# A change to a kernel

A Trainium2 kernel in Tile. Each change is traced through the code before it is run; then its result is given, and at the end why.

## The inputs

From the reference program:

~~~python
D_MODEL = 1024
BATCH = 1
SEQ = 1024
DEPTH = 1
DEC_BATCH = 8
DEC_SEQ = 4
PAST_LEN = 1024
PAGE_SIZE = 128
CHUNK = 128
A_GROUPS = 4
A_GROUP_DIM = 128
A_WIDTH = A_GROUPS * A_GROUP_DIM
HEAD_DIM = 64
KV_HEADS = 4
DIL_PAIRS = ((128, 1), (512, 4), (2048, 16))
N_DIL = len(DIL_PAIRS)
Q_HEADS = N_DIL * KV_HEADS
Q_W = Q_HEADS * HEAD_DIM
KV_W = KV_HEADS * HEAD_DIM
BAND = 128
MAX_WINDOW = 2048
C_WIDTH = 512
CONV_W = 3
D_FF = -(-(8 * D_MODEL) // (3 * 256)) * 256
EPS = 1e-6
SPLIT_SIZES = (A_WIDTH, A_WIDTH, Q_W, KV_W, KV_W, C_WIDTH, C_WIDTH, C_WIDTH, D_MODEL, D_MODEL, D_MODEL)
SPLIT_IDX = tuple(sum(SPLIT_SIZES[:i + 1]) for i in range(len(SPLIT_SIZES) - 1))
IN_W = sum(SPLIT_SIZES)
kernel_name = 'hybrid_gated_gmlp_dilated_conv_decoder_step'
_drawn_inputs = setup_inputs
def setup_inputs(seed: int = 0) -> dict:
    key = jax.random.key(seed)
    ks = jax.random.split(key, 24)
    f32 = jnp.float32
    def nrm(i, shape, scale):
        return jax.random.normal(ks[i], shape, f32) * scale
    win = min(MAX_WINDOW, PAST_LEN)
    return {
        'x_prompt': nrm(0, (BATCH, SEQ, D_MODEL), 1.0),
        'x_sample': nrm(1, (DEC_BATCH, DEC_SEQ, D_MODEL), 1.0),
        'cache_k_win': nrm(2, (DEPTH, DEC_BATCH, win, KV_HEADS, HEAD_DIM), 1.0),
        'cache_v_win': nrm(3, (DEPTH, DEC_BATCH, win, KV_HEADS, HEAD_DIM), 1.0),
        'state_conv': nrm(4, (DEPTH, DEC_BATCH, CONV_W - 1, C_WIDTH), 1.0),
        'g_pre_mix': 1.0 + nrm(5, (DEPTH, D_MODEL), 0.02),
        'g_post_mix': 1.0 + nrm(6, (DEPTH, D_MODEL), 0.02),
        'g_pre_ffn': 1.0 + nrm(7, (DEPTH, D_MODEL), 0.02),
        'g_post_ffn': 1.0 + nrm(8, (DEPTH, D_MODEL), 0.02),
        'w_in': nrm(9, (DEPTH, D_MODEL, IN_W), D_MODEL ** -0.5),
        'a_ln_g': 1.0 + nrm(10, (DEPTH, A_WIDTH), 0.02),
        'a_ln_b': nrm(11, (DEPTH, A_WIDTH), 0.02),
        'a_ws': nrm(12, (DEPTH, A_GROUPS, CHUNK, CHUNK), CHUNK ** -0.5),
        'a_bs': 1.0 + nrm(13, (DEPTH, A_GROUPS, CHUNK), 0.02),
        'c_conv_w': nrm(14, (DEPTH, CONV_W, C_WIDTH), CONV_W ** -0.5),
        'c_conv_b': nrm(15, (DEPTH, C_WIDTH), 0.02),
        'w_br_a': nrm(16, (DEPTH, A_WIDTH, D_MODEL), A_WIDTH ** -0.5),
        'w_br_b': nrm(17, (DEPTH, KV_W, D_MODEL), KV_W ** -0.5),
        'w_br_c': nrm(18, (DEPTH, C_WIDTH, D_MODEL), C_WIDTH ** -0.5),
        'b_gate': nrm(19, (DEPTH, 3 * D_MODEL), 0.02),
        'w_o': nrm(20, (DEPTH, D_MODEL, D_MODEL), D_MODEL ** -0.5),
        'w_ff_gate': nrm(21, (DEPTH, D_MODEL, D_FF), D_MODEL ** -0.5),
        'w_ff_up': nrm(22, (DEPTH, D_MODEL, D_FF), D_MODEL ** -0.5),
        'w_ff_down': nrm(23, (DEPTH, D_FF, D_MODEL), D_FF ** -0.5),
    }
def setup_inputs(seed=0):
    import zlib
    import numpy as np
    out = dict(_drawn_inputs(seed))
    spreads = {}
    factors = {'g_post_mix': 3.324,
     'g_pre_ffn': 3.443,
     'g_post_ffn': 56.138,
     'a_ln_g': 19.941,
     'a_ln_b': 20.26,
     'a_bs': 6.192,
     'c_conv_b': 4.378,
     'b_gate': 8.0}
    for name, (base, spread) in spreads.items():
        noise = np.random.default_rng([zlib.crc32(name.encode()), seed]).standard_normal(out[name].shape)
        drawn = base * np.exp(spread * noise) if base else spread * noise
        out[name] = jnp.asarray(drawn.astype(out[name].dtype))
    for name, factor in factors.items():
        out[name] = (out[name] * factor).astype(out[name].dtype)
    return out
~~~

## The kernel

This version passes the check below. Parts that the changes do not touch are left out, as marked.

~~~python
from contextlib import ExitStack, nullcontext
from itertools import chain
import concourse.bass as bass
import concourse.tile as tile
from concourse import mybir
from concourse._compat import with_exitstack
F32 = mybir.dt.float32
F32R = mybir.dt.float32r
AF = mybir.ActivationFunctionType
ALU = mybir.AluOpType
AX = mybir.AxisListType
P = 128
D = 1024
KD = D // P
TP = 1024
TS = 32
T = TP + TS
NB = 3
BW = T // NB
PB = (BW, BW, TP - 2 * BW)
LW = BW
QW = T // 4
QP = 288
H = 64
NKV = 4
AW = 512
FF = 2816
NF = FF // P
DIL = (1, 4, 16)
EPS = 1e-6
NEG = -1.0e30
REFETCH = 4
NKS = 672
SLOPES = [[2.0 ** (-8.0 * (g * NKV + h + 1) / 12.0) * DIL[g] for h in range(NKV)] for g in range(3)]
U_K, U_UA, U_Q, U_C, U_G = 0, 2, 6, 12, 24
U_BA, U_BC, U_BB = 48, 52, 56
U_O, U_FF = 58, 66
N_UNITS = U_FF + 2 * NF
NP = NF // 2
NC = (NP + 1) // 2
def _unit_order():
    n = [(u, False) for u in range(U_G)]
    n[U_UA + 1] = (U_UA + 1, True)
    n += [(u, False) for u in (U_G, U_G + 1, )]
    n += [(U_BA, False), (U_BB, False), (U_BA + 1, False), (U_BA + 2, False), (U_BB + 1, False), (U_BA + 3, False)]
    n += [(u, False) for u in range(U_BC, U_BC + 4)]
    n += [(U_O + f, f >= REFETCH) for f in range(KD)]
    n += [(U_O + f, False) for f in range(REFETCH)] * 3
    return n
@with_exitstack
def tile_decoder_step(ctx: ExitStack, tc: tile.TileContext, i, o):
    nc = tc.nc
    SB, PS = bass.MemoryType.SB, bass.MemoryType.PSUM
    cp = ctx.enter_context(tc.tile_pool(name="cp", bufs=1))
    up = ctx.enter_context(tc.tile_pool(name="up", bufs=32))
    wp = ctx.enter_context(tc.tile_pool(name="wp", bufs=3))
    sp = ctx.enter_context(tc.tile_pool(name="sp", bufs=2))
    front = ExitStack()
    vp = front.enter_context(tc.tile_pool(name="vp", bufs=3))
    banked = ExitStack()
    pp = banked.enter_context(tc.tile_pool(name="pp", bufs=2, space=PS))
    dp = ctx.enter_context(tc.tile_pool(name="dp", bufs=1, space=bass.MemoryType.DRAM))
    serial = [0]
    def nm(s):
        serial[0] += 1
        return f"{s}_{serial[0]}"
    def U(dt=F32, w=T):
        return up.tile([P, w], dt, tag="U", name=nm("U"))
    def V(dt=F32):
        return vp.tile([P, T], dt, tag="V", name=nm("V"))
    banks = {"mm": 2, "s": 4, "t": 1, "o": 1}
    turn = [0]
    def psum(tag=None):
        if tag is None:
            turn[0] += 1
            tag = ("mm", "s", "s")[turn[0] % 3]
        return pp.tile([P, 512], F32, tag=tag, name=nm(tag), bufs=banks[tag])
    def norm_bank():
        return psum("t")
    def const(name, shape, src=None, dt=F32):
        t = cp.tile(shape, dt, tag=name, name=name)
        if src is not None:
            fill(t, src)
        return t
    def small(shape, tag, bufs=2, dt=F32):
        return sp.tile(shape, dt, tag=tag, name=nm(tag), bufs=bufs)
    def tmp(tag="ta"):
        return small([P, 2 * QW], tag, 3)
    def claim(*tiles):
        for t in tiles:
            nc.gpsimd.memset(t[:, :1].bitcast(F32), 0.0)
    def split(x, hi, lo, eng=None):
        nc.scalar.copy(hi, x)
        (eng or nc.vector).tensor_tensor(out=lo, in0=x, in1=hi.bitcast(F32), op=ALU.subtract)
    as_written = [False]
    def matmul(*a, **k):
        ins = nc.tensor.matmul(*a, **k)
        return tc.keep_in_program_order(ins) if as_written[0] else ins
    def mm3(out, w, x, start, stop, onto=False):
        matmul(out, w[0], x[0], start=start, stop=False, skip_group_check=onto)
        matmul(out, w[0], x[1], start=False, stop=False, skip_group_check=onto)
        matmul(out, w[1], x[0], start=False, stop=stop, skip_group_check=onto)
    order = _unit_order()
    ready, fetched, pace = [], [0], [None]
    def load(n):
        raw = wp.tile([P, 1024], F32, tag="wr", name=nm("wr"), bufs=3)
        pace[0] = nc.sync.dma_start(out=raw, in_=i["w"][n])
        return raw
    def fill(out, in_):
        with tc.issue_after(pace[0].ins):
            nc.sync.dma_start(out=out, in_=in_)
    def fetch(n, spare=False, raw=None):
        raw = raw or load(n)
        if spare:
            kept = U_O <= n < U_O + REFETCH + 2
            hi, lo = (V(F32R) if kept else U(F32R))[:, :1024], (V(F32R) if n == U_O + REFETCH else U(F32R))[:, :1024]
        else:
            hi = wp.tile([P, 1024], F32R, tag="wh", name=nm("wh"), bufs=3)
            lo = wp.tile([P, 1024], F32R, tag="wl", name=nm("wl"), bufs=3)
        split(raw, hi, lo)
        return hi, lo
    def ahead(n):
        while len(ready) < n and fetched[0] < len(order):
            m, spare = order[fetched[0]]
            ready.append((m, fetch(m, spare)))
            fetched[0] += 1
    def unit(n, more=1):
        ahead(1 + more)
        m, halves = ready.pop(0)
        assert m == n, (m, n)
        return halves
    def bs(b):
        return slice(b * BW, (b + 1) * BW)
# ... lines 134 to 137 left out
    last = nc.scalar.activation(small([P, 12], "r4")[:, :4], ones[:, :4], AF.Square)
    def rstd(*sums, out=None, soon=True):
        w = sums[0].shape[-1]
        n = w // 32
        ps = norm_bank()
        with tc.high_priority() if soon else nullcontext():
            for q, s in enumerate(sums):
                matmul(ps[:, :w], ones, s, start=q == 0, stop=q == len(sums) - 1)
        t = tmp("tb")[:, :w]
        nc.vector.transpose(t, ps[:, :w])
        r = small([P, 12], "r4")[:, :n]
# ... lines 149 to 158 left out
    G_PM, G_QM, G_PF, G_QF, V_BG, V_CW, V_CB = 0, 8, 16, 24, 32, 56, 68
    def vec(off):
        return vecs[:, off : off + 1]
    h_hi = [U(F32R) for _ in range(KD)]
    h_lo = [U(F32R) for _ in range(KD)]
    def load_blk(src, parts=1, ts=None):
        ts = ts or [U() for _ in range(3)]
        for q in range(3):
            n = min(3, KD - 3 * q)
            step = n if parts == 1 else 1
            for c in range(0, n, step):
                nc.sync.dma_start(
                    out=ts[q][:, c * BW : (c + step) * BW], in_=src[:, 3 * q + c : 3 * q + c + step, :]
                )
        return ts
    def blk(ts, k):
        return ts[k // 3][:, (k % 3) * BW : (k % 3 + 1) * BW]
    def first_sums(xt):
        sums = []
        for q in range(2):
            ssum = small([P, LW], "ssum", 3)[:, :BW]
            for k in range(4 * q, 4 * q + 4):
                sq = ssum if k % 4 == 0 else tmp()[:, :BW]
                nc.scalar.activation(sq, blk(xt, k), AF.Square)
                if k % 4:
                    nc.vector.tensor_add(ssum, ssum, sq)
            sums.append(ssum)
        return sums
    def proj(w, b, ps):
        for k in range(KD):
            c = slice(k * P, (k + 1) * P)
            mm3(
                ps[:, :BW],
                (w[0][:, c], w[1][:, c]),
                (h_hi[k][:, bs(b)], h_lo[k][:, bs(b)]),
                k == 0,
                k == KD - 1,
            )
# ... lines 197 to 199 left out
    after = [last.ins]
    def then(f, *args):
        with tc.issue_after(after[0]):
            return f(*args)
    def scale_in(xt, k0, k1):
        for k in range(k0, k1):
            x, hi, lo = blk(xt, k), h_hi[k][:, bs(0)], h_lo[k][:, bs(0)]
            with tc.issue_after(after[0]):
                last = nc.scalar.activation(hi, x, AF.Copy, scale=vec(G_PM + k))
            after[0] = last.ins
            nc.vector.scalar_tensor_tensor(
                out=lo, in0=x, scalar=vec(G_PM + k), in1=hi.bitcast(F32), op0=ALU.mult, op1=ALU.subtract
            )
    def rows_norm(b, xt):
        rstd(*then(first_sums, xt), out=rb[:, bs(b)], soon=False)
    h_dram = dp.tile([P, KD, T], F32, tag="h_dram", name="h_dram")
    def normed(b, xt):
        for k in range(KD):
            x = blk(xt, k)
            nc.vector.scalar_tensor_tensor(
                out=x, in0=x, scalar=vec(G_PM + k), in1=rb[:, bs(b)], op0=ALU.mult, op1=ALU.mult
            )
            split(x, h_hi[k][:, bs(b)], h_lo[k][:, bs(b)])
# ... lines 223 to 230 left out
    raw = [wp.tile([P, 1024], F32, tag="wr", name=nm("wr"), bufs=3)]
# ... lines 232 to 237 left out
    w4 = [[wp.tile([P, 1024], F32R, tag=t, name=nm(t), bufs=3) for t in ("wh", "wl")]]
# ... lines 239 to 247 left out
    for b in range(NB):
        pss = [psum() for _ in range(4)]
        for f in range(2):
            proj(w4[f], b, pss[f])
# ... lines 252 to 258 left out
        for f in range(4):
            dst, ps = (kT[f] if f < 2 else uT[f - 2])[:, bs(b)], pss[f][:, :BW]
            if b == 0:
                nc.vector.tensor_tensor(out=dst, in0=ps, in1=rb[:, bs(0)], op=ALU.mult)
                ps = dst
            elif f < 2:
# ... lines 265 to 270 left out
    HV = (AW + 256) // 2
    def wv_half(c):
        wv = []
        for k2 in range(KD // 2):
            raw = wp.tile([P, 1024], F32, tag="wr", name=nm("wr"), bufs=3)
            nc.sync.dma_start(out=raw[:, : 2 * HV], in_=i["wv"][c, k2])
            hi, lo = U(F32R), U(F32R)
            split(raw[:, : 2 * HV], hi[:, : 2 * HV], lo[:, : 2 * HV])
            for q in range(2):
                wv.append((hi[:, q * HV : (q + 1) * HV], lo[:, q * HV : (q + 1) * HV]))
        return wv
    hs = wp.tile([P, 1024], F32R, tag="wh", name=nm("wh"), bufs=3)
# ... lines 283 to 289 left out
    v_dram = dp.tile([TP, 256], F32, tag="v_dram", name="v_dram")
    v_smp = const("v_smp", [TS, 256])
    gv = [U(F32, 1024) for _ in range(5)]
    def gvt(n):
        return gv[n // 2][:, (n % 2) * AW : (n % 2 + 1) * AW]
    mv = const("mv", [P, 9, 2])
    nc.vector.memset(mv, 1.0)
    def va_stats(n, rows):
        st = small([P, 6], "bst")
        nc.vector.bn_stats(out=st[:rows], in_=gvt(n)[:rows])
        nc.vector.bn_aggr(out=mv[:rows, n, :], in_=st[:rows])
# ... lines 301 to 356 left out
        fill=0.0,
# ... lines 358 to 365 left out
        fill=0.0,
# ... lines 367 to 389 left out
    outs = dp.tile([10, P, T], F32, tag="outs", name="outs")
# ... lines 391 to 404 left out
        ps = psum("s")
# ... lines 406 to 415 left out
    st_dram = dp.tile([TP, 3, 8], F32, tag="st_dram", name="st_dram")
    oT = [[None, None] for _ in range(3)]
    def regroup(dst, ps, g, b):
        d, n0, n = DIL[g], b * BW, PB[b]
        nc.vector.tensor_scalar(
            out=dst[:, :TP].rearrange("p (c a) -> p c a", c=d)[:, :, n0 // d : (n0 + n) // d],
            in0=ps[:, :n].rearrange("p (a c) -> p c a", c=d),
            scalar1=H ** -0.5,
            scalar2=None,
            op0=ALU.mult,
        )
# ... lines 427 to 446 left out
    for g in range(3):
# ... lines 448 to 475 left out
        for hp in range(2):
# ... lines 477 to 503 left out
            for n in range(8):
# ... lines 505 to 508 left out
                if n % 2 == 0:
                    pss = [psum("s"), psum("s")]
                pt = tmp()[:, :512].rearrange("p (h k) -> p h k", h=2)
                nmax = small([P, 2], "nmax", 4)
                for h in range(2):
                    hs_ = slice(h * 64, (h + 1) * 64)
                    ps = pss[h][:, (n % 2) * 256 : (n % 2) * 256 + nk * P]
                    nc.tensor.matmul(
                        ps,
                        qT[hs_, n * P : (n + 1) * P],
                        kg[hp][hs_, k0 : k0 + nk * P],
                        start=True,
                        stop=True,
                    )
                    nc.vector.tensor_tensor_reduce(
# ... lines 524 to 527 left out
                        scalar=-3.0e38,
                        op0=ALU.add,
                        op1=ALU.max,
                        accum_out=stg[:, n, hp * 2 + h : hp * 2 + h + 1],
                    )
                nc.vector.tensor_scalar(
                    out=nmax, in0=stg[:, n, hp * 2 : hp * 2 + 2], scalar1=-1.0, scalar2=None, op0=ALU.mult
                )
                for h in range(2):
# ... lines 537 to 543 left out
                    )
                tp = psum("t")
                for h in range(2):
                    for c in range(nk):
                        at = (h * nk + c) * P
                        last = nc.tensor.transpose(tp[:, at : at + P], pt[:, h, c * P : (c + 1) * P], ident)
                pT = tmp("tb")
                nc.vector.tensor_copy(pT[:, : 2 * nk * P], tp[:, : 2 * nk * P])
                late.append((n, nk, pT))
                if n % 2 and n > 1:
                    with tc.issue_after(last.ins):
                        for _ in range(2):
# ... lines 556 to 574 left out
    def sample_set(se):
        hp, bg = se // 2, se % 2
        msk = U()
        fill(msk[:, :NKS], i["maskS"][se])
        kv = [U() for _ in range(5)]
        for q in range(5):
            fill(kv[q][:, :1024], i["kv"][hp, bg, q])
        if se == 0:
            fill(hmask, i["hmask"])
        for _ in range(3):
            yield
        pa, pb = psum("s"), psum("s")
        rows = [slice(32 * j, 32 * j + 32) for j in range(4)]
        qb = [qs[:, hp, bg * 4 + j, :] for j in range(4)]
        for j, r in enumerate(rows):
            nc.tensor.matmul(
                pa[r, :512], qb[j], kv[j // 2][:, (j % 2) * 512 : (j % 2 + 1) * 512], start=True, stop=True
            )
        for j, r in enumerate(rows):
            nc.tensor.matmul(pb[r, :P], qb[j], kv[2][:, j * P : (j + 1) * P], start=True, stop=True)
        for j, r in enumerate(rows):
            nc.tensor.matmul(pb[r, P : P + TS], qb[j], kS[:, hp, :], start=True, stop=True)
        s = msk
        m0 = small([P, 1], "m0")
        m = stS[:, 0, se : se + 1]
        nc.vector.tensor_tensor_reduce(
            out=s[:, :512], in0=pa, in1=msk[:, :512], scale=1.0, scalar=-3.0e38,
            op0=ALU.add, op1=ALU.max, accum_out=m0,
        )
        nc.vector.tensor_tensor_reduce(
            out=s[:, 512:NKS], in0=pb[:, :160], in1=msk[:, 512:NKS], scale=1.0, scalar=m0,
            op0=ALU.add, op1=ALU.max, accum_out=m,
        )
        nm_ = small([P, 1], "nms")
        nc.vector.tensor_scalar(out=nm_, in0=m, scalar1=-1.0, scalar2=None, op0=ALU.mult)
        nc.scalar.activation(
            s[:, :NKS], s[:, :NKS], AF.Exp, bias=nm_, accum_out=stS[:, 1, se : se + 1]
        )
        yield
        pT = U()
        tp = psum("t")
        for c in range(4):
            nc.tensor.transpose(tp[:, c * P : (c + 1) * P], s[:, c * P : (c + 1) * P], ident)
        nc.vector.tensor_copy(pT[:, :512], tp)
        tp = psum("t")
        nc.tensor.transpose(tp[:, :P], s[:, 512:640], ident)
        nc.tensor.transpose(tp[:TS, P : 2 * P], s[:, 640:NKS], ident)
        nc.vector.tensor_copy(pT[:, 512:640], tp[:, :P])
        nc.vector.tensor_copy(pT[:TS, 640:768], tp[:TS, P : 2 * P])
        yield
        po = psum("o")
        for c in range(5):
            for j, r in enumerate(rows):
                m = j * 5 + c + 4
                vc = kv[2 + m // 8][:, (m % 8) * P : (m % 8 + 1) * P]
                nc.tensor.matmul(
                    po[r, :P], pT[:, c * P + 32 * j : c * P + 32 * j + 32], vc,
                    start=c == 0, stop=False,
                )
        for j, r in enumerate(rows):
            nc.tensor.matmul(
                po[r, :P], pT[:TS, 640 + 32 * j : 640 + 32 * j + 32], v_smp[:, hp * P : (hp + 1) * P],
                start=False, stop=True,
            )
        nc.scalar.copy(oS[:, se, :], po[:, :P])
        yield
    def branch_in(o0, nk, xs):
        ts = [U() for _ in range(nk)]
        for k, t in enumerate(ts):
            fill(t, outs[o0 + k])
        for t in ts:
            yield
            xs.append((U(F32R), U(F32R)))
            split(t, *xs[-1])
    def mix_groups():
# ... lines 650 to 666 left out
        for g in range(3):
            dst = den if g == 0 else dtmp
            nc.vector.tensor_tensor(out=dst, in0=rw[:, :, g * 4 : g * 4 + 4], in1=dn[g], op=ALU.mult)
            if g:
                nc.vector.tensor_add(den, den, dtmp)
        nc.vector.reciprocal(den, den)
        for g in range(3):
            s = rw[:, :, g * 4 : g * 4 + 4]
            nc.vector.tensor_tensor(out=s, in0=s, in1=den, op=ALU.mult)
        yield
        yield
        rT = U(F32R, TP)[:12], U(F32R, TP)[:12]
        for half in range(2):
            tp = psum("t")
            for n in range(4):
                nc.tensor.transpose(tp[:12, n * P : (n + 1) * P], rw[:, half * 4 + n, :], ident)
# ... lines 683 to 686 left out
        for hp in range(2):
            for g in range(3):
                for half in range(2):
                    ps = psum("s")
                    for q in range(2):
                        nc.tensor.matmul(
# ... lines 693 to 703 left out
                    if g == 0:
                        nc.vector.tensor_tensor(out=dst, in0=ps, in1=oT[0][hp][:, half * 512 : (half + 1) * 512], op=ALU.mult)
                    else:
                        t5 = tmp("tb")[:, :512]
                        nc.vector.tensor_tensor(
                            out=t5.rearrange("p (a c) -> p a c", c=d), in0=psv, in1=src, op=ALU.mult
                        )
                        nc.vector.tensor_add(dst, dst, t5)
                yield
            nc.scalar.dma_start(out=outs[4 + hp][:, :TP], in_=ob[hp][:, :TP])
    def sample_sum():
        tp = psum("t")
        nc.tensor.transpose(tp[:4, :P], stS[:, 0, :], ident)
        nc.tensor.transpose(tp[:4, P : 2 * P], stS[:, 1, :], ident)
        sT = tmp()[:4, : 2 * P]
        nc.vector.tensor_copy(sT, tp[:4, : 2 * P])
        mv4 = sT[:, :P].rearrange("p (j g x) -> p j g x", j=4, x=8)
# ... lines 721 to 724 left out
        nc.vector.tensor_tensor(out=mxs, in0=mxs, in1=mv4[:, :, 2, :], op=ALU.max)
        ws = tmp()[:4, :P]
        nc.vector.memset(ws, 0.0)
        wv4 = ws.rearrange("p (j g x) -> p j g x", j=4, x=8)
        for g in range(3):
            nc.vector.tensor_tensor(out=wv4[:, :, g, :], in0=mv4[:, :, g, :], in1=mxs, op=ALU.subtract)
        nc.scalar.activation(ws, ws, AF.Exp)
        dsum = small([4, 4, 8], "dsum", 1)
        dt2 = small([4, 4, 8], "dt2", 1)
        for g in range(3):
            dst = dsum if g == 0 else dt2
            nc.vector.tensor_tensor(out=dst, in0=wv4[:, :, g, :], in1=dv4[:, :, g, :], op=ALU.mult)
            if g:
                nc.vector.tensor_add(dsum, dsum, dt2)
        nc.vector.reciprocal(dsum, dsum)
        for g in range(3):
            nc.vector.tensor_tensor(out=wv4[:, :, g, :], in0=wv4[:, :, g, :], in1=dsum, op=ALU.mult)
        yield
        tp = psum("t")
        nc.tensor.transpose(tp[:, :4], ws, ident[:4, :4])
        rS = small([P, 4], "rS", 1)
        nc.vector.tensor_copy(rS, tp[:, :4])
        for hp in range(2):
            yield
            ps = psum("t")
            for bg in range(2):
                se = hp * 2 + bg
                nc.vector.scalar_tensor_tensor(
                    out=oS[:, se, :], in0=oS[:, se, :], scalar=rS[:, se : se + 1], in1=hmask, op0=ALU.mult, op1=ALU.mult
                )
                nc.tensor.matmul(ps[:, bg * 16 : bg * 16 + 16], oS[:, se, :], selS, start=True, stop=True)
            obs = small([P, TS], "obs")
            nc.scalar.copy(obs, ps[:, :TS])
            nc.scalar.dma_start(out=outs[4 + hp][:, TP:], in_=obs)
    cst = const("cst", [P, 4, 8, 2], i["cst"])
    convo = const("convo", [P, 4, 18])
    def conv(f, z, yb):
        zs = small([P, 8, 6], "zs")
        nc.vector.tensor_copy(zs[:, :, 0:2], cst[:, f])
        nc.vector.tensor_copy(zs[:, :, 2:6], z[:, TP:].rearrange("p (b t) -> p b t", t=4))
        nc.vector.tensor_copy(convo[:, f, 0:2], z[:, TP - 2 : TP])
        nc.vector.tensor_copy(convo[:, f, 2:18].rearrange("p (b t) -> p b t", t=2), zs[:, :, 4:6])
        yield
        y = V()
        cw = [vec(V_CW + 3 * f + t) for t in range(3)]
        cb_ = vec(V_CB + f)
        nc.vector.tensor_scalar(
            out=y[:, :TP], in0=z[:, :TP], scalar1=cw[2], scalar2=cb_, op0=ALU.mult, op1=ALU.add
        )
        ys = y[:, TP:].rearrange("p (b t) -> p b t", t=4)
        nc.vector.tensor_scalar(
            out=ys, in0=zs[:, :, 2:6], scalar1=cw[2], scalar2=cb_, op0=ALU.mult, op1=ALU.add
        )
        for s in (1, 2):
            nc.vector.scalar_tensor_tensor(
                out=y[:, s:TP], in0=z[:, : TP - s], scalar=cw[2 - s], in1=y[:, s:TP], op0=ALU.mult, op1=ALU.add
            )
            nc.vector.scalar_tensor_tensor(
                out=ys, in0=zs[:, :, 2 - s : 6 - s], scalar=cw[2 - s], in1=ys, op0=ALU.mult, op1=ALU.add
            )
            yield
        nc.vector.tensor_mul(y, y, yb)
        nc.scalar.dma_start(out=outs[6 + f], in_=y)
        if f == 3:
            nc.scalar.dma_start(out=o["conv"], in_=convo)
        yield
    attn = chain(mix_groups(), *(sample_set(se) for se in range(4)), sample_sum())
    taps = iter(())
    def tick():
        next(taps, None)
        next(attn, None)
    sets = [[None] * 8, [None] * 8]
    def qs_(q):
        return slice(q * QW, (q + 1) * QW)
    def put(n, x, s):
        hi, lo = U(F32R), U(F32R)
        split(x, hi, lo)
        sets[s][n] = [(hi[:, qs_(k)], lo[:, qs_(k)]) for k in range(4)]
    def halves(s, b11, b21, b12, b22):
        def sub(out, a, b):
            nc.vector.tensor_tensor(out=out, in0=a, in1=b, op=ALU.subtract)
        sub(b12, b12, b11)
        sub(b22, b22, b12)
        yield
        sub(b11, b22, b11)
        sub(b21, b21, b22)
        put(2, b22, s)
        yield
        put(3, b11, s)
        put(4, b12, s)
        yield
        put(5, b21, s)
        yield
    turns, wx = {"wr": 0, "wh": 0, "wl": 0}, None
    def ring(tag, dt=F32R):
        turns[tag] += wx is not None
        if turns[tag] % 4 == 1:
            return wx.tile([P, 1024], dt, tag=tag + "x", name=nm(tag), bufs=1)
        return wp.tile([P, 1024], dt, tag=tag, name=nm(tag), bufs=3)
    def pair():
        return pf.tile([P, 1024], F32, tag="pair", name=nm("pair"), bufs=4)
    def raw_unit(n):
        t = ring("wr", F32)
        pace[0] = nc.sync.dma_start(out=t, in_=i["w"][n])
        return t
    def halved(n0, n1, spare):
        r0, r1 = raw_unit(n0), raw_unit(n1)
        a, b = slice(0, 512), slice(512, 1024)
        out = {}
        def parts(n, x, tiles, c):
            hi, lo = tiles[0][:, c], tiles[1][:, c]
            split(x, hi, lo)
            out[n] = hi, lo
        def total(out, x, y, op):
            nc.vector.tensor_tensor(out=out, in0=x, in1=y, op=op)
        t = ring("wh"), ring("wl")
        parts(0, r0[:, a], t, a)
        s1 = tmp("tb")[:, :512]
        total(s1, r1[:, a], r1[:, b], ALU.add)
        total(r1[:, a], r0[:, a], r1[:, a], ALU.subtract)
        total(r0[:, a], s1, r0[:, a], ALU.subtract)
        parts(2, r0[:, a], t, b)
        t = ring("wh"), ring("wl")
        parts(1, r0[:, b], t, a)
        parts(3, r1[:, a], t, b)
        total(r0[:, b], r0[:, b], r0[:, a], ALU.subtract)
        h1 = spare(F32R)
        split(s1, h1[:, a], h1[:, b])
        out[4] = h1[:, a], h1[:, b]
        t = ring("wh"), ring("wl")
        parts(5, r1[:, b], t, a)
        parts(6, r0[:, b], t, b)
        return out
    def banks_for(ss):
        return psum() if len(ss) == 1 else pair()
    def product(ps, w, n, ss, start=True):
        for e, s in enumerate(ss):
            out = ps[:, e * 512 : e * 512 + QW]
            for k in range(4):
                c = slice(k * P, (k + 1) * P)
                mm3(out, (w[n][0][:, c], w[n][1][:, c]), sets[s][n][k], start and k == 0, k == 3, onto=not start)
    def by_set(x, ss):
        return x.rearrange("p (s h t) -> p s h t", s=2, h=2)[:, ss[0] : ss[0] + len(ss)]
    beside = [iter(())]
    def seven(w, ss, c11, c22, c21, c12):
        n = len(ss)
        def view(ps):
            return ps.rearrange("p (s t) -> p s t", s=n)[:, :, :QW]
        def e(tag):
            return tmp(tag).rearrange("p (s t) -> p s t", s=2)[:, :n]
        def add(out, ps, y):
            nc.vector.tensor_tensor(out=out, in0=view(ps), in1=y, op=ALU.add)
        p1, u2, u3 = e("ta"), e("tb"), e("ta")
        A, B = banks_for(ss), banks_for(ss)
        product(A, w, 0, ss)
        nc.scalar.copy(p1, view(A))
        next(beside[0], None)
        product(B, w, 2, ss)
        add(u2, B, p1)
        next(beside[0], None)
        product(A, w, 1, ss, start=False)
        c11(view(A))
        next(beside[0], None)
        C, E = banks_for(ss), banks_for(ss)
        product(C, w, 3, ss)
        add(u3, C, u2)
        product(E, w, 4, ss)
        t22 = c22(None)
        t22 = e("tb") if t22 is None else t22
        add(t22, E, u3)
        c22(t22)
        product(C, w, 5, ss, start=False)
        c21(view(C), u2)
        product(E, w, 6, ss, start=False)
        c12(view(E), u2, t22)
    def left(gen):
        for _ in gen:
            pass
    def quarters(s):
        ts = []
        for q in (2 * s, 2 * s + 1):
            for c in range(2):
                t = (V if q == 2 and c else U)()
                fill(t.rearrange("p (f t) -> p f t", f=4), h_dram[:, 4 * c : 4 * c + 4, qs_(q)])
                ts.append(t)
        return ts
    others = iter(())
    for f in range(4):
        z, yb = U(), U()
        for q, dst in enumerate((z, yb)):
            w = unit(U_C + 3 * f + q)
            for b in range(NB):
                ps = psum("mm")
                proj(w, b, ps)
                nc.scalar.copy(dst[:, bs(b)], ps[:, :BW])
                tick()
                if f == 3:
                    next(others, None)
        w = unit(U_C + 3 * f + 2)
        for b in range(NB):
            ps = psum("mm")
            proj(w, b, ps)
            nc.vector.tensor_tensor(out=z[:, bs(b)], in0=ps[:, :BW], in1=z[:, bs(b)], op=ALU.mult)
            tick()
        left(taps)
        taps = conv(f, z, yb)
        if f == 2:
            left(attn)
            others = halves(0, *quarters(0))
    left(others)
    sig_dram = dp.tile([24, P, T], F32, tag="sig_dram", name="sig_dram")
    def bias_of(u):
        return vec(V_BG + (u if u < 8 else u + 8 if u < 16 else u - 8))
    def sigmoid(out, ps, u):
        nc.scalar.activation(out, ps, AF.Sigmoid, bias=bias_of(u))
    for s in range(2):
        even, odd = qs_(2 * s), qs_(2 * s + 1)
        sets[s][0] = [(h_hi[k][:, even], h_lo[k][:, even]) for k in range(4)]
        sets[s][1] = [(h_hi[k][:, even], h_lo[k][:, even]) for k in range(4, KD)]
        sets[s][6] = [(h_hi[k][:, odd], h_lo[k][:, odd]) for k in range(4, KD)]
    as_written[0] = True
    for u in range(2):
        sig, w = V(), unit(U_G + u)
        for b in range(NB):
            ps = psum()
            proj(w, b, ps)
            sigmoid(sig[:, bs(b)], ps[:, :BW], u)
            if u == 0 and b == 0:
                left(taps)
                others = halves(1, *quarters(1))
            next(others, None)
        nc.scalar.dma_start(out=sig_dram[u], in_=sig)
    left(others)
    banked.close()
    mid = ExitStack()
    pf = mid.enter_context(tc.tile_pool(name="pf0", bufs=4, space=PS, reuse_waits="tile"))
    def gates(w, u, ss, a0, a1):
        v0, v1 = by_set(a0, ss), by_set(a1, ss)
        def add(out, ps, u2, u):
            nc.vector.tensor_tensor(out=out, in0=ps, in1=u2, op=ALU.add)
            sigmoid(out, out, u)
        def c22(t):
            if t is not None:
                sigmoid(t, t, u + 1)
            return v1[:, :, 1]
        seven(
            w, ss, lambda ps: sigmoid(v0[:, :, 0], ps, u), c22,
            lambda ps, u2: add(v1[:, :, 0], ps, u2, u + 1),
            lambda ps, u2, t: add(v0[:, :, 1], ps, u2, u),
        )
    for u in range(2, 24, 2):
        w = halved(U_G + u, U_G + u + 1, V)
        a0, a1 = V(), V()
        gates(w, u, (0, 1), a0, a1)
        nc.scalar.dma_start(out=sig_dram[u], in_=a0)
        nc.scalar.dma_start(out=sig_dram[u + 1], in_=a1)
    mid.close()
    banked = ExitStack()
    pp = banked.enter_context(tc.tile_pool(name="pp1", bufs=2, space=PS, reuse_waits="tile"))
    mg = []
    def gated(u):
        sig = V()
        fill(sig, sig_dram[u])
        return sig
    def merge(j, ts, sig, w, xs, first=False):
        ps = psum()[:, : ts.stop - ts.start]
        nk = len(xs)
        for k in range(nk):
            c = ((j % (KD // nk)) * nk + k) * P
            mm3(
                ps, (w[0][:, c : c + P], w[1][:, c : c + P]), (xs[k][0][:, ts], xs[k][1][:, ts]),
                k == 0, k == nk - 1,
            )
        dst, s = mg[j][:, ts], sig[:, ts]
        nc.vector.tensor_tensor(out=dst if first else s, in0=ps, in1=s, op=ALU.mult)
        if not first:
            nc.vector.tensor_add(dst, dst, s)
    xs_a, xs_b, xs_c = [], [], []
    coming = chain(branch_in(0, 4, xs_a), branch_in(4, 2, xs_b), branch_in(6, 4, xs_c))
    for _ in range(7):
        next(coming)
    for j in range(KD):
        sig_a, sig_b = gated(j), gated(16 + j)
        if j % 2 == 0:
            wa = unit(U_BA + j // 2)
        if j % 4 == 0:
            wb = unit(U_BB + j // 4)
        mg.append(U())
        for b in range(NB):
            merge(j, bs(b), sig_a, wa, xs_a, True)
        for b in range(NB):
            merge(j, bs(b), sig_b, wb, xs_b)
        next(coming, None)
    left(coming)
    def qblk(ts, k):
        return ts[k // 4][:, (k % 4) * QW : (k % 4 + 1) * QW]
    mx_hi, mx_lo = ([[U(F32R), U(F32R)] for _ in range(4)] for _ in range(2))
    for j in range(KD):
        sig = gated(8 + j)
        if j % 2 == 0:
            wbr = unit(U_BC + j // 2)
        if j < KD - 1:
            for b in range(NB):
                merge(j, bs(b), sig, wbr, xs_c)
        for q in range(4):
            if j == KD - 1:
                merge(j, qs_(q), sig, wbr, xs_c)
            split(mg[j][:, qs_(q)], qblk(mx_hi[q], j), qblk(mx_lo[q], j))
    x1_dram = dp.tile([P, KD, T], F32, tag="x1_dram", name="x1_dram")
    mixes, held, squares = [None] * 4, [], [None]
    def wo_mm(q, f0, f1):
        if f0 == 0:
            mixes[q] = [U(), U()], [U(), U()], tmp("tb")
            first = qblk(mixes[q - 1][0] if q else mx_hi[0], 0)[:, :1].bitcast(F32)
            for t in (*mixes[q][0], *mixes[q][1]):
                nc.scalar.copy(t[:, :1], first)
            for c in range(2):
                nc.sync.dma_start(out=mixes[q][1][c], in_=i["xQ"][q, c])
        mix, _, ssum = mixes[q]
        for f in range(f0, f1):
            if q == 0 or f < REFETCH:
                w = unit(U_O + f)
                if f >= REFETCH:
                    held.append(w)
            else:
                w = held[f - REFETCH]
            ps = psum()[:, :QW]
            for k in range(KD):
                c = slice(k * P, (k + 1) * P)
                mm3(ps, (w[0][:, c], w[1][:, c]), (qblk(mx_hi[q], k), qblk(mx_lo[q], k)), k == 0, k == KD - 1)
            nc.scalar.activation(qblk(mix, f), ps, AF.Copy, scale=vec(G_QM + f))
            if f % 2 == 0:
                squares[0] = tmp() if f else ssum
            sq = squares[0]
            nc.scalar.activation(sq[:, f % 2 * QW : (f % 2 + 1) * QW], ps, AF.Square)
            if f % 2 and f > 1:
                nc.vector.tensor_add(ssum, ssum, sq)
    def folded(s):
        nc.vector.tensor_add(s[:, :QW], s[:, :QW], s[:, QW:])
        return s[:, :QP]
    def by_token(x, r):
        v = x.rearrange("p (f t) -> p f t", f=4)
        nc.vector.tensor_tensor(out=v, in0=v, in1=r[:, :QW].unsqueeze(1).to_broadcast([P, 4, QW]), op=ALU.mult)
    def wo_norm(q):
        mix, x, ssum = mixes[q]
# ... lines 1070 to 1072 left out
        for c in range(2):
            by_token(mix[c], r)
            nc.vector.tensor_add(mix[c], mix[c], x[c])
            for h in range(2):
                sq = tmp() if s2 else tmp("tb")
                nc.scalar.activation(sq, mix[c][:, 2 * h * QW : 2 * (h + 1) * QW], AF.Square)
                if s2:
# ... lines 1080 to 1091 left out
        for c in range(2):
            v = x[c].rearrange("p (f t) -> p f t", f=4)
            nc.vector.tensor_tensor(
                out=v, in0=mix[c].rearrange("p (f t) -> p f t", f=4),
                in1=r[:, :QW].unsqueeze(1).to_broadcast([P, 4, QW]), op=ALU.mult,
            )
            for f in range(4 * c, 4 * c + 4):
# ... lines 1099 to 1101 left out
    def part(*gens):
        for g in gens:
            if next(g, 1) is None:
                return
    t_dram = dp.tile([7, NC, P, T], F32, tag="t_dram", name="t_dram")
    def gate_up(f, w, ss, a):
        av = by_set(a, ss)
        def up(ps, u2):
            t = tmp("ta").rearrange("p (s t) -> p s t", s=2)[:, : len(ss)]
            nc.vector.tensor_tensor(out=t, in0=ps, in1=u2, op=ALU.add)
            nc.vector.tensor_tensor(out=av[:, :, 0], in0=t, in1=av[:, :, 0], op=ALU.mult)
        def gate(ps, u2, t22):
            nc.vector.tensor_tensor(out=av[:, :, 1], in0=ps, in1=u2, op=ALU.add)
            nc.scalar.activation(av[:, :, 1], av[:, :, 1], AF.Silu)
            nc.vector.tensor_tensor(out=av[:, :, 1], in0=t22, in1=av[:, :, 1], op=ALU.mult)
        seven(w, ss, lambda ps: nc.scalar.activation(av[:, :, 0], ps, AF.Silu), lambda t: None, up, gate)
    def spill(f, a):
        p, v = f // 2, by_set(a, (0, 1))
        def out(n, x):
            at = t_dram[n, p // 2, :, p % 2 * 2 * QW : (p % 2 + 1) * 2 * QW]
            nc.scalar.dma_start(out=at.rearrange("p (s t) -> p s t", s=2), in_=x)
        def sub(n, x, y, z):
            nc.vector.tensor_tensor(out=x, in0=y, in1=z, op=ALU.subtract)
            out(n, x)
        if f % 2 == 0:
            out(0, v[:, :, 0])
            evens.append(v)
            return iter(())
        out(6, v[:, :, 1])
        out(1, v[:, :, 0])
        b11, b12, b21, b22 = *(evens[p][:, :, h] for h in range(2)), *(v[:, :, h] for h in range(2))
        def parts():
            sub(4, b12, b12, b11)
            sub(2, b22, b22, b12)
            yield
            sub(3, b11, b22, b11)
            sub(5, b21, b21, b22)
            yield
        return parts()
    evens = []
    DIRECT = 2
    todo = []
    def tock():
        for g in todo:
            if next(g, 1) is None:
                return
    for q in range(4):
# ... lines 1149 to 1155 left out
    def as_is(f):
        r = raw_unit(U_FF + f)
        hi = V(F32R)[:, :1024] if f > 1 else ring("wh")
        lo = V(F32R)[:, :1024] if f == 3 else ring("wl")
        split(r, hi, lo)
        return hi, lo
    def quarter(w, q, a):
        for half in range(2):
            ps = psum()[:, :QW]
            for k in range(KD):
                c = slice(k * P, (k + 1) * P)
                x = sets[q // 2][((0, 1), (7, 6))[q % 2][k // 4]][k % 4]
                mm3(ps, (w[half][0][:, c], w[half][1][:, c]), x, k == 0, k == KD - 1)
            if half:
                nc.vector.tensor_tensor(out=a[:, qs_(q)], in0=ps, in1=a[:, qs_(q)], op=ALU.mult)
            else:
                nc.scalar.activation(a[:, qs_(q)], ps, AF.Silu)
            tock()
    firsts = []
    todo.append(halves(0, *mixes[0][1], *mixes[1][1]))
    for f in range(DIRECT):
        w = as_is(2 * f), as_is(2 * f + 1)
# ... lines 1178 to 1181 left out
    for g in todo:
        for _ in g:
            pass
    todo = [halves(1, *mixes[2][1], *mixes[3][1])]
    w = halved(U_FF + 2 * DIRECT, U_FF + 2 * DIRECT + 1, U)
    for f, (v, a) in enumerate(firsts):
        quarter(v, 3, a)
# ... lines 1189 to 1192 left out
    gate_up(DIRECT, w, (0,), a)
    left(beside[0])
    gate_up(DIRECT, w, (1,), a)
    beside[0] = spill(DIRECT, a)
    front.close()
    banked.close()
    wx = ctx.enter_context(tc.tile_pool(name="wx", bufs=1, reuse_waits="tile"))
    mid = ExitStack()
    pf = mid.enter_context(tc.tile_pool(name="pf", bufs=4, space=PS, reuse_waits="tile"))
    s1_dram = dp.tile([NC, P, 1024], F32, tag="s1_dram", name="s1_dram")
    ORDER = (0, 1, 2, 3, 5, 4, 6)
    steps = [(n, c) for n in ORDER for c in range(NC)]
    a11, a12 = [None] * NC, [None] * NC
    def tiles_of(c):
        return min(2, NP - 2 * c)
    def coming_in(n, c):
        nk = tiles_of(c)
        t = U()
        nc.sync.dma_start(out=t[:, : nk * 2 * QW], in_=t_dram[n, c, :, : nk * 2 * QW])
        rs = []
        for src in {0: (0,), 1: (1,), 2: (2, 3), 3: (2,), 5: (3,), 4: (-1,), 6: ()}[n]:
            r = U() if n < 2 else ring("wr", F32)
            r = r[:, : nk * 512]
            nc.sync.dma_start(out=r, in_=(i["wd"][src] if src >= 0 else s1_dram)[c, :, : nk * 512])
            rs.append(r)
        return t[:, : nk * 2 * QW], rs
    def operands(n, c, t, rs):
        def total(out, x, y, op):
            nc.vector.tensor_tensor(out=out, in0=x, in1=y, op=op)
# ... lines 1222 to 1225 left out
        elif n == 2:
            s1, r = rs
            total(s1, s1, r, ALU.add)
            nc.scalar.dma_start(out=s1_dram[c, :, : s1.shape[1]], in_=s1)
            total(r, s1, a11[c], ALU.subtract)
# ... lines 1231 to 1239 left out
        if n == 1:
            total(r, r, a11[c], ALU.add)
        elif n == 4:
            total(a12[c], a12[c], r, ALU.subtract)
# ... lines 1244 to 1246 left out
    loads, made = {}, {}
    def prepare(m, ahead=4, ready=3):
        for e in range(m, min(m + ahead, len(steps))):
            if e not in loads:
                loads[e] = coming_in(*steps[e])
        for e in range(m, min(m + ready + (m > len(steps) - 5), len(steps))):
            if e not in made:
                made[e] = operands(*steps[e], *loads[e])
    def starting():
        prepare(0, 2, 0)
        yield
        prepare(0, 3, 1)
        yield
    for f in range(DIRECT + 1, NF):
        w = halved(U_FF + 2 * f, U_FF + 2 * f + 1, U)
        a = U()
        if f == NF - 1:
            beside[0] = chain(beside[0], starting())
        gate_up(f, w, (0, 1), a)
        left(beside[0])
        beside[0] = spill(f, a)
    left(beside[0])
    mid.close()
    pd = ctx.enter_context(tc.tile_pool(name="pd", bufs=1, space=PS, reuse_waits="tile"))
    def bank(j):
        return pd.tile([P, 512], F32, tag=f"bank{j}", name=nm("bank"), bufs=1)
    def onto_bank(j, n, c, ops):
        w, x = ops
        nk = tiles_of(c)
        fresh = n in (0, 2, 3, 4)
        for k in range(nk):
            cw = slice(k * 512 + j % 4 * P, k * 512 + (j % 4 + 1) * P)
            cx = slice(k * 2 * QW + j // 4 * QW, k * 2 * QW + (j // 4 + 1) * QW)
            mm3(
                banks8[j][:, :QW], (w[0][:, cw], w[1][:, cw]), (x[0][:, cx], x[1][:, cx]),
                fresh and c == 0 and k == 0, c == NC - 1 and k == nk - 1, onto=not fresh,
            )
    acc = [[None, None] for _ in range(4)]
    def part_of(q, c, f):
        if acc[q][c] is None:
            acc[q][c] = U()
        return acc[q][c][:, f * QW : (f + 1) * QW]
    def taken(j, n):
        s, f = j // 4, j % 4
        ps, u = banks8[j][:, :QW], part_of(2 * s + 1, 0, f)
        if n < 2:
            nc.scalar.copy(u if n == 0 else part_of(2 * s, 0, f), ps)
            return
        out = {2: u, 6: u, 5: part_of(2 * s, 1, f)}.get(n)
        if out is None:
            out = part_of(2 * s + 1, 1, f)
        nc.vector.tensor_tensor(out=out, in0=ps, in1=out if n in (2, 4, 6) else u, op=ALU.add)
# ... lines 1299 to 1333 left out
        at = p * NC
# ... lines 1335 to 1361 left out
_OUTS = {
# ... lines 1363 to 1422 left out
def cache_positions():
    return list(range(512, TP)) + [16 * m + r for r in range(4) for m in range(32)]
# ... lines 1425 to 1427 left out
    def cols(w, c0, n=P):
        k = w.shape[0] // P
        return w[:, c0 : c0 + n].reshape(k, P, n).transpose(1, 0, 2).reshape(P, k * n)
# ... lines 1431 to 1448 left out
    def fvec(v):
        return v.reshape(-1, P).T
# ... lines 1451 to 1478 left out
def kernel(**inputs):
# ... lines 1480 to 1486 left out
    for n, v in given.items():
        v = np.ascontiguousarray(v)
        arrays[f"in_{n}"] = v
        ins[n] = nc.dram_tensor(f"in_{n}", v.shape, mybir.dt.from_np(v.dtype), kind="ExternalInput").ap()
    for n, s in _OUTS.items():
        outs[n] = nc.dram_tensor(f"out_{n}", s, F32, kind="ExternalOutput").ap()
# ... lines 1493 to 1498 left out
    conv = r["out_conv"].transpose(2, 1, 0).reshape(18, 512)
# ... lines 1500 to 1512 left out
~~~

## The check

Each version is built for the chip and then run in the instruction-level simulator with its race detector on. The run must end, and the outputs must be finite and agree with the reference within bounds. A version can fail by a data race, a semaphore race, a deadlock, NaN or inf, wrong values, a read of memory that it has not written, or a refusal by the build. The simulator fills memory that was never written with NaN and refuses most reads of bytes that still belong to an earlier tile. Tile gives a tile its slot at its first write; tiles of one tag take their slots in the order in which the code first writes them, while other ready work may be reordered; a deadlock over slots is found when the kernel is built.

## Change 1, to the kernel above

~~~diff
--- before.py
+++ after.py
@@ -39,7 +39,7 @@
 NP = NF // 2
 NC = (NP + 1) // 2
 def _unit_order():
-    n = [(u, False) for u in range(U_G)]
+    n = [(u, False) for u in range(U_C + 6)]
     n[U_UA + 1] = (U_UA + 1, True)
     n += [(u, False) for u in (U_G, U_G + 1, )]
     n += [(U_BA, False), (U_BB, False), (U_BA + 1, False), (U_BA + 2, False), (U_BB + 1, False), (U_BA + 3, False)]
@@ -758,14 +758,14 @@
             nc.scalar.dma_start(out=outs[4 + hp][:, TP:], in_=obs)
     cst = const("cst", [P, 4, 8, 2], i["cst"])
     convo = const("convo", [P, 4, 18])
-    def conv(f, z, yb):
+    def conv(f, z, yb, room):
         zs = small([P, 8, 6], "zs")
         nc.vector.tensor_copy(zs[:, :, 0:2], cst[:, f])
         nc.vector.tensor_copy(zs[:, :, 2:6], z[:, TP:].rearrange("p (b t) -> p b t", t=4))
         nc.vector.tensor_copy(convo[:, f, 0:2], z[:, TP - 2 : TP])
         nc.vector.tensor_copy(convo[:, f, 2:18].rearrange("p (b t) -> p b t", t=2), zs[:, :, 4:6])
         yield
-        y = V()
+        y = room()
         cw = [vec(V_CW + 3 * f + t) for t in range(3)]
         cb_ = vec(V_CB + f)
         nc.vector.tensor_scalar(
@@ -792,6 +792,7 @@
     taps = iter(())
     def tick():
         next(taps, None)
+        next(attn, None)
         next(attn, None)
     sets = [[None] * 8, [None] * 8]
     def qs_(q):
@@ -855,8 +856,9 @@
         parts(5, r1[:, b], t, a)
         parts(6, r0[:, b], t, b)
         return out
+    paired = [False]
     def banks_for(ss):
-        return psum() if len(ss) == 1 else pair()
+        return psum() if len(ss) == 1 and not paired[0] else pair()
     def product(ps, w, n, ss, start=True):
         for e, s in enumerate(ss):
             out = ps[:, e * 512 : e * 512 + QW]
@@ -908,8 +910,9 @@
                 fill(t.rearrange("p (f t) -> p f t", f=4), h_dram[:, 4 * c : 4 * c + 4, qs_(q)])
                 ts.append(t)
         return ts
-    others = iter(())
-    for f in range(4):
+    def second():
+        yield from halves(1, *quarters(1))
+    for f in range(2):
         z, yb = U(), U()
         for q, dst in enumerate((z, yb)):
             w = unit(U_C + 3 * f + q)
@@ -918,8 +921,6 @@
                 proj(w, b, ps)
                 nc.scalar.copy(dst[:, bs(b)], ps[:, :BW])
                 tick()
-                if f == 3:
-                    next(others, None)
         w = unit(U_C + 3 * f + 2)
         for b in range(NB):
             ps = psum("mm")
@@ -927,11 +928,9 @@
             nc.vector.tensor_tensor(out=z[:, bs(b)], in0=ps[:, :BW], in1=z[:, bs(b)], op=ALU.mult)
             tick()
         left(taps)
-        taps = conv(f, z, yb)
-        if f == 2:
-            left(attn)
-            others = halves(0, *quarters(0))
-    left(others)
+        taps = conv(f, z, yb, V)
+    left(attn)
+    others = chain(halves(0, *quarters(0)), second())
     sig_dram = dp.tile([24, P, T], F32, tag="sig_dram", name="sig_dram")
     def bias_of(u):
         return vec(V_BG + (u if u < 8 else u + 8 if u < 16 else u - 8))
@@ -944,16 +943,17 @@
         sets[s][6] = [(h_hi[k][:, odd], h_lo[k][:, odd]) for k in range(4, KD)]
     as_written[0] = True
     for u in range(2):
-        sig, w = V(), unit(U_G + u)
+        sig, w = V(), unit(U_G + u, 1 - u)
         for b in range(NB):
             ps = psum()
             proj(w, b, ps)
             sigmoid(sig[:, bs(b)], ps[:, :BW], u)
-            if u == 0 and b == 0:
-                left(taps)
-                others = halves(1, *quarters(1))
+            left(taps)
             next(others, None)
+            if b:
+                next(others, None)
         nc.scalar.dma_start(out=sig_dram[u], in_=sig)
+    left(taps)
     left(others)
     banked.close()
     mid = ExitStack()
@@ -972,6 +972,45 @@
             lambda ps, u2: add(v1[:, :, 0], ps, u2, u + 1),
             lambda ps, u2, t: add(v0[:, :, 1], ps, u2, u),
         )
+    conv_dram = dp.tile([4, P, T], F32, tag="conv_dram", name="conv_dram")
+    def plain(w, ss, a0, a1):
+        v0, v1 = by_set(a0, ss), by_set(a1, ss)
+        def add(out, ps, u2):
+            nc.vector.tensor_tensor(out=out, in0=ps, in1=u2, op=ALU.add)
+        seven(
+            w, ss, lambda ps: nc.scalar.copy(v0[:, :, 0], ps), lambda t: v1[:, :, 1],
+            lambda ps, u2: add(v1[:, :, 0], ps, u2),
+            lambda ps, u2, t: add(v0[:, :, 1], ps, u2),
+        )
+    def times(w, ss, a0, a1):
+        v0, v1 = by_set(a0, ss), by_set(a1, ss)
+        def mult(out, x):
+            nc.vector.tensor_tensor(out=out, in0=x, in1=out, op=ALU.mult)
+        def added(out, ps, u2):
+            t = tmp("ta").rearrange("p (s t) -> p s t", s=2)[:, : len(ss)]
+            nc.vector.tensor_tensor(out=t, in0=ps, in1=u2, op=ALU.add)
+            mult(out, t)
+        def c12(ps, u2, t22):
+            added(v0[:, :, 1], ps, u2)
+            mult(v1[:, :, 1], t22)
+        seven(
+            w, ss, lambda ps: mult(v0[:, :, 0], ps), lambda t: None,
+            lambda ps, u2: added(v1[:, :, 0], ps, u2), c12,
+        )
+    z = V(), V()
+    w = halved(U_C + 6, U_C + 9, V)
+    paired[0] = True
+    for s in range(2):
+        plain(w, (s,), *z)
+    paired[0] = False
+    ahead(1)
+    times(halved(U_C + 8, U_C + 11, V), (0, 1), *z)
+    yb = V(), V()
+    for k in range(2):
+        nc.scalar.dma_start(out=conv_dram[k], in_=z[k])
+    plain(halved(U_C + 7, U_C + 10, V), (0, 1), *yb)
+    for k in range(2):
+        nc.scalar.dma_start(out=conv_dram[2 + k], in_=yb[k])
     for u in range(2, 24, 2):
         w = halved(U_G + u, U_G + u + 1, V)
         a0, a1 = V(), V()
@@ -1000,7 +1039,16 @@
         if not first:
             nc.vector.tensor_add(dst, dst, s)
     xs_a, xs_b, xs_c = [], [], []
-    coming = chain(branch_in(0, 4, xs_a), branch_in(4, 2, xs_b), branch_in(6, 4, xs_c))
+    coming = chain(
+        branch_in(0, 4, xs_a), branch_in(4, 2, xs_b), branch_in(6, 2, xs_c), iter((None,) * 3), branch_in(8, 2, xs_c)
+    )
+    def conv_late(k):
+        z, yb = U(), U()
+        fill(z, conv_dram[k])
+        fill(yb, conv_dram[2 + k])
+        yield
+        yield from conv(2 + k, z, yb, U)
+    taps = chain(conv_late(0), conv_late(1))
     for _ in range(7):
         next(coming)
     for j in range(KD):
@@ -1012,8 +1060,11 @@
         mg.append(U())
         for b in range(NB):
             merge(j, bs(b), sig_a, wa, xs_a, True)
+            next(taps, None)
         for b in range(NB):
             merge(j, bs(b), sig_b, wb, xs_b)
+        if j == 3:
+            left(taps)
         next(coming, None)
     left(coming)
     def qblk(ts, k):
~~~

### Trace

1. Hunks in order.
 - `_unit_order`: the single-unit list stops at `U_C + 6` = 18 (units 0..17), then 24 and 25.
 - `conv` takes `room` as allocator for `y` (tag U or V).
 - `tick` advances `attn` twice.
 - `paired` makes `banks_for` return a `pair` for one set.
 - `second()` delays `quarters(1)`. The f loop runs twice, then `left(attn)`, and `others` chains both halves.
 - The U_G loop: `unit(U_G + u, 1 - u)`, `left(taps)` each trip, more steps of `others`.
 - New `conv_dram`, `plain`, `times`; three `halved` calls on units 18..23; V tiles z and yb.
 - `coming` is re-chained with three None; `conv_late` uses U; `taps` is stepped in merges, with `left(taps)` at j == 3.

2. Unit order. f=0 asks for 12, 13, 14 and f=1 for 15, 16, 17. The list then gives 24, 25 and U_BA. `n[U_UA + 1]` is index 3, unchanged. u=0: `ahead(2)` makes 24 and 25 ready. u=1: `ahead(1)` fetches nothing more. `ahead(1)` after `plain` fetches U_BA, and `unit(U_BA)` later pops it. Every assertion holds.

3. Is each late unit the right one? Formerly z = unit 12+3f, yb = 13+3f, and z was multiplied by 14+3f. For f=2,3 these are 18/21, 19/22 and 20/23. The code has `halved(U_C + 6, U_C + 9)`, `(U_C + 7, U_C + 10)`, `(U_C + 8, U_C + 11)`. They match.

4. Outputs of `seven`. `gates` puts c11 in v0 half 0, c21 in v1 half 0, c12 in v0 half 1 and c22 in v1 half 1. `plain` places them the same way. Its `c22` lambda returns `v1[:, :, 1]`, which `add(t22, E, u3)` fills; the second call has no effect. In `times`, `c22` returns None, so t22 is a tb tile, and `c12` ends with `mult(v1[:, :, 1], t22)`. All four quarters of z are multiplied once. `by_set` covers 2·2·264 = 1056 columns, so z and yb are fully written before the DMA.

5. Shapes with `paired`. pair is [P,1024]; view with s=1 gives [P,1,1024] cut to 264. `product` writes `ps[:, 0:264]`, inside one 2 KiB bank. Four pairs of two banks fill PSUM, and pp is closed before pf opens. Each of A, B, C, E starts its own group; the later `start=False` products land on A, C, E after a complete group, on the same columns, so the written bits are set. The vector operations take one PSUM input each, and `nc.scalar.copy` writes fp32 to SBUF. All are legal.

6. wh/wl slots with the sets separate. `plain(w, (0,))` then `plain(w, (1,))` needs parts 0, 2 again after 5, 6 have been used. So all three wh and all three wl tiles are live at once, and matmuls are in program order. Would U_BA hold one of the three? `unit(U_G + u, 1 - u)` with u=1 leaves it unfetched, and `ahead(1)` stands after both passes. Unit 25's tiles die with its projections. Three slots suffice.

7. The next `halved` runs with U_BA holding one slot, leaving two. Its third tile waits for products 0 and 2, which read only the first tile; those use both sets in one call, so the first tile is then free. Progress is possible.

8. V slots (3). First writes: h1 of the first `halved`, z0, z1; then the second h1, which waits for product 4 of set 1, before any further V is needed. Then the third h1, yb0, yb1. After product 4 of `times` the second h1 is free; z0 and z1 are freed by their DMAs, which depend only on `times`. Pair A may wait for yb0, but its wait ends with z's DMA. Before this: sig0, y of conv 1, sig1, then b21 at the sixth step of `others`; sig0 and y leave through DMAs written earlier. No cycle appears.

9. ta/tb slots. In `times`, ta serves p1, u3 and two t; p1 is dead after u2, u3 after t22. tb serves u2 and t22 plus the next s1: three.

10. U slots (32) during `halves`. h takes 16. z, yb of conv 1 add 2 and quarters(0) 4: 22. `left(taps)` frees the two. Set 0 ends with 8, giving 24. quarters(1) adds 3 U and one V: 27. put 2: 29, then 28 as b22 frees; put 3: 30, 29; put 4: 31, 30; put 5: 32. It fits exactly, and conv 1's tiles are already released since `left(taps)` precedes the sixth step.

11. Are all sets made before use? The steps are 1+2+2 per u, ten in all, against eight yields. Entries 0, 1 and 6 come from h.

12. Attention. 18 ticks give 36 steps, and `left(attn)` finishes before `as_written[0] = True`. The code order inside `attn` is unchanged; sample sets use 7 U beside h 16 and at most 4 z/yb, so 27. The mix_groups allocation is partly left out, but it now overlaps no more conv tiles than before. outs[4], outs[5] are still written before `branch_in(4, 2)`.

13. `coming`. Seven steps: a's fills and splits, b's, then c's two fills from outs[6], outs[7], written by conv 0 and 1. j=0 splits the first; j=1 the second and meets the first None; j=2 and j=3 take the others. j=4 starts `branch_in(8, 2)`. Are outs[8], outs[9] written by then? Taps step three times per j: conv_late(0) takes steps 1-5, and the sixth starts conv_late(1), which ends in j=3; `left(taps)` at j=3 precedes `next(coming)`. The DMAs come earlier in the code, and Tile orders the DRAM read after them. xs_c ends in order 6, 7, 8, 9.

14. U in merges. At j=3: a 8, b 4, c 4, mg 4, conv 3 = 23. At the end 12+8+8 = 28, the old count; the mx tiles then follow as before. V only holds the sig tiles there, as y is `room()` = U.

15. Names. `conv(2 + k, ...)` selects cst, cw and convo for f=2,3, and the o["conv"] DMA runs at f == 3, after all four convo parts. Numerically, units 18..23 pass through the same seven-product scheme as the gates, with hi/lo splits; small fp32 growth reaches the conv state output, whose bound is not printed.

16. Weighing: no certain fault found. The riskiest new use is the three wh/wl tiles across two single-set passes, closed by `unit(U_G + u, 1 - u)` and the late `ahead(1)`; next is the exact 32 of U, closed by `left(taps)`. What remains is slot deadlock in unseen scheduling. The forecast is a pass.

Verdict before the run: it passes the check (chance of passing: 83 in 100).

### Result

The version passed the check.

## Why change 1 passed

A near version deadlocked:

~~~text
DeadlockException: Deadlock detected!
Tile wr_706_4523 (needed by I-4524, InstDMACopy from kernel.py::829) is waiting for a slot of tag 'wr' of pool 'wp' (bufs=3); all of that tag's slots are held by wr_681_4295, wr_682_4297, wr_705_4521.
Tile wh_689_4319 (needed by I-4321, InstTensorCopy from kernel.py::93) is waiting for a slot of tag 'wh' of pool 'wp' (bufs=3); all of that tag's slots are held by wh_666_4187, wh_683_4299, wh_686_4309.
If the tiles on a line above must be live at the same time, raise bufs= for their tag or give some of them another tag.
  line 1543, in kernel: with tile.TileContext(nc) as tc:
~~~

From that version to this one:

~~~diff
--- before.py
+++ after.py
@@ -944,5 +944,5 @@
     as_written[0] = True
     for u in range(2):
-        sig, w = V(), unit(U_G + u)
+        sig, w = V(), unit(U_G + u, 1 - u)
         for b in range(NB):
             ps = psum()
@@ -1004,4 +1004,5 @@
         plain(w, (s,), *z)
     paired[0] = False
+    ahead(1)
     times(halved(U_C + 8, U_C + 11, V), (0, 1), *z)
     yb = V(), V()
~~~

The tightest place is `wh`/`wl`, three slots each. `halved` fills three tiles per tag: parts 0 and 2, then 1 and 3, then 5 and 6. `for s in range(2): plain(w, (s,), *z)` reads them in two passes, and `as_written[0] = True` keeps the matmuls in program order. Set 1's product 0 follows set 0's products 5 and 6, so the first tile cannot be released before the third is written. All three slots are needed at once.

`unit(U_G + u, 1 - u)` makes the u=1 call `ahead(1)`, already met by unit 25. U_BA is fetched only by the `ahead(1)` placed after both passes.

In the near version the u=1 call was `ahead(2)`, which fetched U_BA early. Its tile sat in a slot until the merges: likely `wh_666_4187`, with `wh_683_4299` and `wh_686_4309` the first two tiles of the first `halved`. `wh_689_4319`, likely the third, then waits for a tile whose last reader stands behind the third's own readers. The `wr` line fits as a consequence: `wr_681_4295` and `wr_682_4297` are likely the raw tiles still to be split, and `wr_706_4523` a raw tile of the next `halved`. The slot and order rules come from the code and message.

On a chip. No chip run of this version is shown, and a pass in the simulator leaves that open.

The trace in hindsight. The forecast was right, and step 6 decided it: three tiles live across both passes, with U_BA not yet fetched. Step 7 covers the next `halved` with two slots left.

Two steps miscount. `halves` yields four times, so `quarters(1)` starts at the fifth step of `others`, the last of u=0. Step 8's "sig1, then b21 at the sixth step" is false: b21 is first written before sig1. Step 10's "precedes the sixth step" should read fifth. Its total of 32 U tiles holds, as 16 for h and 16 for the two sets.

Step 12 rests partly on left-out lines of `mix_groups`, and step 15 on an unprinted bound. The pass settles both for the simulator, with the doubt about slot deadlock in step 16.

To carry over. When a product over several weight tiles is split into two passes in program order, count every weight tile as live until the second pass, and add any tile that a prefetch has already placed in the same ring.
